# A change to a kernel

A Trainium2 kernel in Tile. Each change is traced through the code before it is run; then its result is given, and at the end why.

## The inputs

From the reference program:

~~~python
D_MODEL = 1024
BATCH = 1
SEQ = 1024
DEPTH = 1
CHUNK = 64
MIX_WIDTH = D_MODEL
POOL_WIDTH = D_MODEL // 2
POOL_GROUPS = 4
POOL_GROUP_DIM = POOL_WIDTH // POOL_GROUPS
POOL_WINDOWS = (2, 4, 8, 16)
GDN_WIDTH = MIX_WIDTH - POOL_WIDTH
GDN_HEADS = 4
GDN_HEAD_DIM = GDN_WIDTH // GDN_HEADS
CONV_WIDTH = 4
D_FF = 4 * D_MODEL
EPS = 1e-6
IN_WIDTH = POOL_WIDTH + 4 * GDN_WIDTH + 2 * GDN_HEADS
kernel_name = "hybrid_pool_gdn_trunk"
_drawn_inputs = setup_inputs
def setup_inputs(seed: int = 0) -> dict:
    key = jax.random.key(seed)
    ks = jax.random.split(key, 16)
    nrm = jax.random.normal
    H, Dh = GDN_HEADS, GDN_HEAD_DIM
    x = nrm(ks[0], (BATCH, SEQ, D_MODEL), jnp.float32)
    norm_mix = 1.0 + 0.02 * nrm(ks[1], (DEPTH, D_MODEL), jnp.float32)
    w_in = nrm(ks[2], (DEPTH, D_MODEL, IN_WIDTH), jnp.float32) * D_MODEL ** -0.5
    conv_w = nrm(ks[3], (DEPTH, CONV_WIDTH, 3 * GDN_WIDTH), jnp.float32) * CONV_WIDTH ** -0.5
    w_pool = nrm(ks[4], (DEPTH, POOL_GROUPS, POOL_GROUP_DIM, POOL_GROUP_DIM), jnp.float32) * POOL_GROUP_DIM ** -0.5
    pool_scale = 1.0 + 0.1 * nrm(ks[5], (DEPTH, POOL_WIDTH), jnp.float32)
    a_log = jnp.log(jax.random.uniform(ks[6], (DEPTH, H), jnp.float32, 1.0, 16.0))
    dt = jnp.exp(jax.random.uniform(ks[7], (DEPTH, H), jnp.float32, math.log(1e-3), math.log(1e-1)))
    dt_bias = dt + jnp.log(-jnp.expm1(-dt))
    gdn_norm = 1.0 + 0.02 * nrm(ks[8], (DEPTH, Dh), jnp.float32)
    w_out = nrm(ks[9], (DEPTH, MIX_WIDTH, D_MODEL), jnp.float32) * MIX_WIDTH ** -0.5
    norm_mlp = 1.0 + 0.02 * nrm(ks[10], (DEPTH, D_MODEL), jnp.float32)
    w_up = nrm(ks[11], (DEPTH, D_MODEL, D_FF), jnp.float32) * D_MODEL ** -0.5
    w_down = nrm(ks[12], (DEPTH, D_FF, D_MODEL), jnp.float32) * D_FF ** -0.5
    norm_final = 1.0 + 0.02 * nrm(ks[13], (D_MODEL,), jnp.float32)
    return {"x": x, "norm_mix": norm_mix, "w_in": w_in, "conv_w": conv_w, "w_pool": w_pool,
            "pool_scale": pool_scale, "a_log": a_log, "dt_bias": dt_bias, "gdn_norm": gdn_norm,
            "w_out": w_out, "norm_mlp": norm_mlp, "w_up": w_up, "w_down": w_down,
            "norm_final": norm_final}
def setup_inputs(seed=0):
    import zlib
    import numpy as np
    out = dict(_drawn_inputs(seed))
    spreads = {}
    factors = {'norm_mix': 3.284,
     'gdn_norm': 20.044,
     'norm_mlp': 11.431,
     'norm_final': 20.313,
     'pool_scale': 2.874}
    for name, (base, spread) in spreads.items():
        noise = np.random.default_rng([zlib.crc32(name.encode()), seed]).standard_normal(out[name].shape)
        drawn = base * np.exp(spread * noise) if base else spread * noise
        out[name] = __import__('jax').numpy.asarray(drawn.astype(out[name].dtype))
    for name, factor in factors.items():
        out[name] = (out[name] * factor).astype(out[name].dtype)
    return out
~~~

## The kernel

This version passes the check below. Parts that the changes do not touch are left out, as marked.

~~~python
from contextlib import ExitStack
import concourse.bass as bass
import concourse.tile as tile
from concourse import mybir
from concourse._compat import with_exitstack
F32 = mybir.dt.float32
F32R = mybir.dt.float32r
F16 = mybir.dt.float16
AF = mybir.ActivationFunctionType
ALU = mybir.AluOpType
PSUM = bass.MemoryType.PSUM
P = 128
D = 1024
S = 1024
FF = 4096
KT = D // P
NT = S // P
NH = 4
HALF = 512
CH = HALF // P
EPS = 1e-6
@with_exitstack
def hybrid_trunk(ctx, tc, x, norm_mix, w_in, conv_w, w_pool, pool_scale, a_log, dt_bias,
                 gdn_norm, w_out, norm_mlp, w_up, w_down, norm_final, out):
    nc = tc.nc
    V, A, G, T = nc.vector, nc.scalar, nc.gpsimd, nc.tensor
# ... lines 27 to 40 left out
    x2, out2 = x[0], out[0]
    w_in2, w_out2, w_up2, w_down2 = w_in[0], w_out[0], w_up[0], w_down[0]
    def opened(**kw):
        c = tc.tile_pool(**kw)
        return c, c.__enter__()
    def close(c):
        c.__exit__(None, None, None)
    const = ctx.enter_context(tc.tile_pool(name="const", bufs=1))
    ws = ctx.enter_context(tc.tile_pool(name="ws", bufs=2))
    big = ctx.enter_context(tc.tile_pool(name="big", bufs=9))
    psa = ctx.enter_context(tc.tile_pool(name="psa", bufs=2, space=PSUM))
    def acc_bank():
        return psa.tile([P, HALF], F32, name="acc", tag="acc")
    def big_tile(nm, shape, dt=F32):
        return big.tile([P] + shape, dt, name=nm, tag="big")
    xin = {}
    def load_x(i):
        xin[i] = []
        for j in range(2):
            t = big_tile("xin", [2, D])
            for e in range(2):
                r0 = (CH * i + 2 * j + e) * P
                nc.sync.dma_start(out=t[:, e, :], in_=x2[r0:r0 + P, :])
            xin[i].append(t)
    ident = const.tile([P, P], F32, name="ident")
    G.memset(ident, 1.0)
    G.affine_select(ident, ident, pattern=[[-1, P]], compare_op=ALU.is_equal, fill=0.0, base=0, channel_multiplier=1)
    mhalf = const.tile([P, 4], F32, name="mhalf")
    G.memset(mhalf, -0.5)
    gpc, gp = opened(name="gp", bufs=1, side="right")
    psgc, psg = opened(name="psg", bufs=6, space=PSUM)
    upc, upp = opened(name="up", bufs=1)
    cvc, cvp = opened(name="cv", bufs=2, side="right")
    def turned(nm, *srcs):
        n = sum(src.shape[0] for src in srcs)
        rows = cvp.tile([n, P], F32, name=f"r{nm}", tag="cy")
        r0 = 0
        for src in srcs:
            nc.sync.dma_start(out=rows[r0:r0 + src.shape[0]], in_=src)
            r0 += src.shape[0]
        return rows, const.tile([P, n], F32, name=nm)
    def turn_rows(rows, cols):
        n = cols.shape[-1]
        pc = work_bank()
        T.transpose(pc[:, :n], rows, ident[:n, :n])
        A.copy(cols, pc[:, :n])
    def work_bank():
        return psg.tile([P, HALF], F32, name="bank", tag="bank")
# ... lines 89 to 91 left out
    last = {}
    def split_w(src, shape, eng, hp=None, ht="wh", lt="wl", bufs=5, rp=None, rbufs=3):
        raw = (rp or ws).tile(shape, F32, name="raw", tag="raw", bufs=rbufs)
        last["load"] = nc.sync.dma_start(out=raw, in_=src)
        hp = hp or ws
        hi = hp.tile(shape, F32R, name=ht, tag=ht, bufs=bufs)
        lo = hp.tile(shape, F32R, name=lt, tag=lt, bufs=bufs)
        A.copy(hi, raw)
        eng.tensor_tensor(lo, raw, hi.bitcast(F32), op=ALU.subtract)
        return hi, lo
    def mm3(acc, wh, wl, mh, ml, first, last, goes_on=False):
        T.matmul(acc, wh, mh, first, False, goes_on)
        T.matmul(acc, wh, ml, False, False, goes_on)
        T.matmul(acc, wl, mh, False, last, goes_on)
    def mm3_steps(acc, wh, wl, mh, ml, first, last):
        T.matmul(acc, wh, mh, start=first, stop=False)
        yield
        T.matmul(acc, wh, ml, start=False, stop=False)
        yield
        T.matmul(acc, wl, mh, start=False, stop=last)
        yield
    def rsqrt(s):
        n = s.shape[-1]
        last["rsqrt"] = G.tensor_tensor(s, s, mhalf[:, :n], op=ALU.pow)
    def rms_rstd(src, junk, st):
        A.activation(junk, src, AF.Square, accum_out=st)
        V.tensor_scalar(st, st, 1.0 / D, EPS, op0=ALU.mult, op1=ALU.add)
        rsqrt(st)
    def rms_tokens(src, xn):
        st = ws.tile([P, 1], F32, name="st", tag="st", bufs=4)
        rms_rstd(src, xn, st)
        V.tensor_scalar(xn, src, st, None, op0=ALU.mult)
    def turn(xs, k, pt, js=range(4)):
        for j in js:
            T.transpose(pt[:, j * P:(j + 1) * P], xs[j][:, k * P:(k + 1) * P], ident)
    def weigh(pt, k, hi, lo, nw):
        A.activation(hi, pt, AF.Copy, scale=nw[:, k:k + 1])
        last["lo"] = V.scalar_tensor_tensor(lo, pt, nw[:, k:k + 1], hi, op0=ALU.mult, op1=ALU.subtract)
    def u_part(i, q):
        return [upp.tile([P, 4, HALF], F32R, name=f"u{m}{i}", tag=f"u{m}", bufs=2) for m in "hl"]
    def norm_u(i):
        xs = []
        for j in range(2):
            xn = big_tile("xn", [2, D])
            for e in range(2):
                rms_tokens(xin[i][j][:, e, :], xn[:, e, :])
                xs.append(xn[:, e, :])
# ... lines 139 to 141 left out
    banks = [acc_bank() if k < 2 else work_bank() for k in range(KT)]
    for j in range(4):
        for k in range(KT):
            turn(xs, k, banks[k], [j])
    for q in range(2):
        th, tl = u_part(0, q)
        for k in range(4):
            weigh(banks[4 * q + k], 4 * q + k, th[:, k, :], tl[:, k, :], nmix)
            u[0][0].append(th[:, k, :])
            u[0][1].append(tl[:, k, :])
    wv = w_in2.rearrange("(k p) c -> p k c", p=P)
    def in_weights(col, eng):
        return [split_w(wv[:, 2 * b:2 * b + 2, col:col + 256], [P, 2, 256], eng) for b in range(4)]
    first_weights = in_weights(512 + 512, G)
    ready = ExitStack()
    for what in ("load", "rsqrt", "lo"):
        ready.enter_context(tc.issue_after(last[what].ins))
    rows, cols = turned("cols", conv_w[0].rearrange("i (t p) -> (i t) p", p=P),
                        pool_scale[0].rearrange("(k p) -> k p", p=P), gdn_norm,
                        norm_mlp[0].rearrange("(k p) -> k p", p=P))
    pscale, gnorm, nmlp = cols[:, 48:52], const.tile([P, 1], F32, name="gnorm"), cols[:, 53:61]
    alog_b = const.tile([P, NH], F32, name="alog_b")
# ... lines 164 to 172 stand in the diff
    V.tensor_scalar(alog_b, alog_b, -1.0, None, op0=ALU.mult)
# ... lines 174 to 197 stand in the diff
        G.memset(m3[:, :, b:2 * b], -1.0)
        G.affine_select(m3, m3, pattern=[[-2 * b, nb], [0, 2 * b]], compare_op=ALU.is_ge, fill=0.0, base=0,
                        channel_multiplier=1)
# ... lines 201 to 213 stand in the diff
        flags[name] = T.now + after
    def start(g):
        strands.append([g, T.now])
    def advance():
        for st in strands:
            if isinstance(st[1], str):
                if st[1] not in flags:
                    continue
                st[1] = flags[st[1]]
            if st[1] <= T.now:
                try:
                    r = next(st[0])
                    st[1] = r if isinstance(r, str) else T.now + r
                except StopIteration:
                    strands.remove(st)
                return True
        return False
    def run(dense):
        for r in dense:
            until = T.now + (r if isinstance(r, float) else 0.0)
            while T.now < until or isinstance(r, str) and not flags.get(r, T.now + 1) <= T.now:
                if not advance():
                    T.now += 0.1
            while advance():
                pass
    def finish():
        while strands:
            if not advance():
                T.now += 0.1
# ... lines 243 to 249 stand in the diff
            T.matmul(pa[:16], wab[:, k, :], lo[k], start=False, stop=(k == KT - 1))
        abT = cvp.tile([16, HALF], F32, name="abT", tag="cy")
        A.copy(abT, pa[:16])
        yield 1.5
# ... lines 254 to 262 stand in the diff
        beta, kds, egl, eg, neg = (small(nm, keep=True) for nm in ("beta", "kds", "egl", "eg", "neg"))
        V.tensor_tensor(ga, ab[:, :, 0:4], dtb_b.unsqueeze(1).broadcast_to(sm), op=ALU.add)
        V.tensor_scalar(gs, ga, -1.0, None, op0=ALU.mult)
        V.tensor_tensor(gs, ga, gs, op=ALU.max)
        A.activation(ge, gs, AF.Exp, scale=-1.0)
        V.tensor_scalar(gu, ge, 1.0, None, op0=ALU.add)
        V.tensor_scalar(gs, gu, -1.0, None, op0=ALU.add)
        V.tensor_tensor(gs, ge, gs, op=ALU.subtract)
        V.reciprocal(gr, gu)
        V.tensor_tensor(gs, gs, gr, op=ALU.mult)
        A.activation(gu, gu, AF.Ln)
        V.tensor_tensor(gu, gu, gs, op=ALU.add)
        V.tensor_scalar(ga, ga, 0.0, None, op0=ALU.max)
        V.tensor_tensor(ga, ga, gu, op=ALU.add)
        V.tensor_tensor(ga, ga, alog_b.unsqueeze(1).broadcast_to(sm), op=ALU.mult)
        V.tensor_copy(g_hi, ga)
        V.tensor_tensor(g_lo, ga, g_hi, op=ALU.subtract)
        A.activation(ge, ab[:, :, 4:8], AF.Exp, scale=-1.0)
        V.tensor_scalar(ge, ge, 1.0, None, op0=ALU.add)
        V.reciprocal(beta, ge)
        yield 6.0
        pg = work_bank()
        n = CH * NH
        for o, w in ((0, u_r), (n, ones_r), (2 * n, upto_r)):
            for first, g in ((True, g_hi), (False, g_lo)):
                T.matmul(pg[:, o:o + n], w, g.rearrange("p c h -> p (c h)"), start=first, stop=not first)
        A.activation(kds, pg[:, 0:n].rearrange("p (c h) -> p c h", h=NH), AF.Exp)
        V.tensor_tensor(kds, kds, beta, op=ALU.mult)
        A.activation(egl, pg[:, n:2 * n].rearrange("p (c h) -> p c h", h=NH), AF.Exp)
        A.activation(eg, pg[:, 2 * n:3 * n].rearrange("p (c h) -> p c h", h=NH), AF.Exp)
        V.tensor_scalar(neg, eg, -1.0, None, op0=ALU.mult)
        res[i] = g_hi, g_lo, beta, kds, egl, eg, neg
        done(f"gates{i}", 1.5)
    def conv_silu(i, acc, t, dst):
        cr = cvp.tile([P, 3 + HALF], F32, name="cr", tag="cr")
        if i == 0:
            V.memset(cr[:, 0:3], 0.0)
        else:
            V.tensor_copy(cr[:, 0:3], chalo[:, t, :])
        A.copy(cr[:, 3:], acc)
        if i == 0:
            V.tensor_copy(chalo[:, t, :], cr[:, HALF:HALF + 3])
        cy = cvp.tile([P, HALF], F32, name="cy", tag="cy")
        tap = [cols[:, e * 12 + t:e * 12 + t + 1] for e in range(4)]
        A.activation(cy, acc, AF.Copy, scale=tap[3])
        for e in range(3):
            V.scalar_tensor_tensor(cy, cr[:, e:e + HALF], tap[e], cy, op0=ALU.mult, op1=ALU.add)
        A.activation(dst, cy, AF.Tanh, scale=0.5)
        V.scalar_tensor_tensor(dst, dst, 1.0, cy, op0=ALU.add, op1=ALU.mult)
    def pool_group(i, acc, g, dst):
        w = 2 << g
        W = 16 + HALF
        pr = cvp.tile([P, W], F32, name="pr", tag="cr")
        if i == 0:
            V.memset(pr[:, 0:16], 0.0)
        else:
            V.tensor_copy(pr[:, 0:16], phalo[:, g, :])
        A.copy(pr[:, 16:], acc)
        if i == 0:
            V.tensor_copy(phalo[:, g, :], pr[:, HALF:HALF + 16])
        cur, n = pr, 1
        while n < w:
            nxt = cvp.tile([P, W], F32, name="nxt", tag="cy")
            V.tensor_copy(nxt[:, 0:n], cur[:, 0:n])
            V.tensor_tensor(nxt[:, n:], cur[:, n:], cur[:, :W - n], op=ALU.add)
# ... lines 328 to 334 stand in the diff
            o = 32
        V.scalar_tensor_tensor(pr[:, o:], cur[:, o:], 1.0 / w, pr[:, o:], op0=ALU.mult, op1=ALU.subtract)
        wr = cvp.tile([P, P], F32, name="wr", tag="wr", bufs=1)
        nc.sync.dma_start(out=wr, in_=w_pool[0, g])
        wgh = cvp.tile([P, P], F32R, name="wgh", tag="wgh", bufs=1)
        wgl = cvp.tile([P, P], F32R, name="wgl", tag="wgl", bufs=1)
        V.tensor_copy(wgh, wr)
        V.tensor_tensor(wgl, wr, wgh, op=ALU.subtract)
        ph = cvp.tile([P, HALF], F32R, name="ph", tag="ph", bufs=1)
        pl = cvp.tile([P, HALF], F32R, name="pl", tag="pl", bufs=1)
        A.copy(ph, pr[:, 16:])
        V.tensor_tensor(pl, pr[:, 16:], ph, op=ALU.subtract)
        yield 8.0 + g
        pp = work_bank()
        mm3(pp, wgh, wgl, ph, pl, True, True)
        A.activation(dst, pp, AF.Copy, scale=pscale[:, g:g + 1])
        done(f"p{i}{g}", 1.5)
    qT, kT, vT, zT, pT = {}, {}, {}, {}, {}
    COL = {"q": (512, qT), "k": (1024, kT), "v": (1536, vT), "z": (2048, zT), "p": (0, pT)}
    def project(i, what, eng, between=None):
        c0, dst = COL[what]
        hi, lo = u[i]
        dst[i] = big_tile(f"{what}T", [NH, HALF])
        for j in range(2):
# ... lines 359 to 361 left out
            wt = first_weights if i == 0 and what == "k" and j == 0 else in_weights(col, eng)
            acc = [acc_bank(), acc_bank()]
            for q in range(2):
                if i == 1 and what == "k" and j == 0:
                    yield f"u1{q}"
                for t in range(2):
                    for k in range(4 * q, 4 * q + 4):
                        wh, wl = (m[:, k % 2, t * P:(t + 1) * P] for m in wt[k // 2])
                        yield from mm3_steps(acc[t], wh, wl, hi[k], lo[k], k == 0, k == KT - 1)
                    if q == 0:
                        continue
                    h = 2 * j + t
                    d = dst[i][:, h, :]
                    if what == "p":
                        start(pool_group(i, acc[t], h, d))
                    elif what == "z":
                        A.activation(d, acc[t], AF.Tanh, scale=0.5)
                        V.scalar_tensor_tensor(d, d, 1.0, acc[t], op0=ALU.add, op1=ALU.mult)
                    else:
                        conv_silu(i, acc[t], "qkv".index(what) * 4 + h, d)
                if i == 0 and what == "p" and j == 1:
                    done(f"u0{q}")
        done(f"{what}{i}", 6.0)
# ... lines 385 to 387 left out
    hs = [P, NH, P]
    def bc(m):
        return m.unsqueeze(1).broadcast_to(hs)
    def bcol(m):
        return m.unsqueeze(2).broadcast_to(hs)
    def flat(m):
        return m.rearrange("p h c -> p (h c)")
    def gt(nm, bufs=1, dt=F32, shape=hs, tag=None):
        return gp.tile(shape, dt, name=nm, tag=tag or nm, bufs=bufs)
    def bank():
        return work_bank().rearrange("p (h c) -> p h c", h=NH)
    def mm(acc, lhsT, rhs, start=True, stop=True):
        for h in range(NH):
            T.matmul(acc[:, h, :], lhsT[:, h, :], rhs[:, h, :], start=start, stop=stop)
    def tr(acc, src):
        for h in range(NH):
            T.transpose(acc[:, h, :], src[:, h, :], ident)
    def squares(src, acc):
        junk = gt("junk", dt=F16, shape=[P, P])
        for h in range(NH):
            A.activation(junk, src[:, h, :], AF.Square, accum_out=acc[:, h:h + 1])
    def of_half(m, c):
        return m[c // CH][:, :, (c % CH) * P:(c % CH + 1) * P]
    def prepare(c, r):
        g_hi, g_lo, beta, kds, egl, eg, neg = (m[:, c % CH, :] for m in gts[c // CH])
        rh, rl = gt("rh", dt=F32R), gt("rl", dt=F32R)
        for dst, gg in ((rh, g_hi), (rl, g_lo)):
            for h in range(NH):
                A.activation(dst[:, h, :], upto, AF.Copy, scale=gg[:, h:h + 1].bitcast(F32))
        yield 2.0 * SLACK
        pd, pk = bank(), bank()
        T.matmul(pd, u_r, flat(rh), start=True, stop=False)
        T.matmul(pd, u_r, flat(rl), start=False, stop=True)
# ... lines 421 to 423 left out
        G.tensor_tensor(dec, dec, bc(upto), op=ALU.mult)
        ds = gt("ds", tag="rh")
        G.tensor_tensor(ds, dec, bc(ident), op=ALU.subtract)
        rk = gt("rk", 2, shape=[P, NH])
        squares(pk, rk)
        V.tensor_scalar(rk, rk, 4 * EPS, None, op0=ALU.add)
        rsqrt(rk)
        kn = gt("kn")
        V.tensor_tensor(kn, pk, bcol(rk), op=ALU.mult)
        yield KHOP
        pn = bank()
        tr(pn, kn)
        knT = gt("knT", 2)
        A.copy(knT, pn)
        kd = gt("kd", 2)
        G.tensor_tensor(kd, kn, bcol(kds), op=ALU.mult)
        yield 1.2 * SLACK
        pm = bank()
        mm(pm, knT, knT)
        m = gt("m")
        for h in range(NH):
            V.scalar_tensor_tensor(m[:, h, :], pm[:, h, :], beta[:, h:h + 1], ds[:, h, :], op0=ALU.mult, op1=ALU.mult)
        m1, m2 = gt("m1", 2, F16), gt("m2", 2, F16)
        V.tensor_copy(m1, m)
        G.tensor_tensor(m2, m, m1, op=ALU.subtract)
        V.tensor_tensor(m1, m1, bc(ident_h), op=ALU.add)
# ... lines 450 to 460 left out
        at = gt("at", 2)
# ... lines 462 to 468 left out
    def invert(c, r):
# ... lines 470 to 472 left out
        V.tensor_tensor(b0, m1, bc(lev[0]), op=ALU.mult)
        V.tensor_tensor(tt, b0, bc(ident_h), op=ALU.add)
        yield 1.0 * SLACK
        pt = bank()
# ... lines 477 to 480 left out
        for l in range(1, 7):
            bl = gt("bl", 2, F16)
# ... lines 483 to 488 left out
            pt, ptt = bank(), bank()
# ... lines 490 to 498 left out
    def correct(c, r):
# ... lines 500 to 505 left out
        V.tensor_tensor(ee, bc(ident), pe, op=ALU.subtract)
        yield 1.0 * SLACK
        p1 = bank()
        mm(p1, ee, tt)
        hh = gt("hh", dt=F16)
        V.tensor_tensor(hh, p1, tt, op=ALU.add)
# ... lines 512 to 519 left out
        V.tensor_tensor(ti, p2, tt, op=ALU.add)
        v = gt("v")
        A.activation(v, pv, AF.Copy, scale=0.5)
# ... lines 523 to 525 left out
    def scan(c, r):
# ... lines 527 to 536 left out
        py = bank()
# ... lines 538 to 566 left out
        on = po if old is not None else gt("on", tag="w")
        V.tensor_tensor(on, po, bcol(so), op=ALU.mult)
        done(f"scan{c}", 1.0)
        yield 4.0 * SLACK
        pt = bank()
        tr(pt, on)
        A.activation(of_half(qT, c), pt, AF.Copy, scale=gnorm)
# ... lines 574 to 604 left out
    def second_u(xs):
        for q in range(2):
            yield f"u0{q}"
            th, tl = u_part(1, q)
            for k in range(4):
                pt = work_bank()
# ... lines 611 to 617 left out
    ht, pools = [], {}
# ... lines 619 to 632 left out
    def out_split(t):
        i, cs = t // CH, (t % CH) * P
        mh = pools["mo"].tile([P, KT, P], F32R, name="mh", tag="mh")
        ml = pools["mo"].tile([P, KT, P], F32R, name="ml", tag="ml")
        for o, src in ((0, pT), (4, qT)):
            A.copy(mh[:, o:o + 4, :], src[i][:, :, cs:cs + P])
            V.tensor_tensor(ml[:, o:o + 4, :], src[i][:, :, cs:cs + P], mh[:, o:o + 4, :], op=ALU.subtract)
        return mh, ml
    def out_proj(t, n, wt, bank, parts=None):
        mh, ml = parts or out_split(t)
        acc = bank()
        for k in range(KT):
            wh, wl = wt[k]
            yield from mm3_steps(acc, mh[:, k, :], ml[:, k, :], wh, wl, k == 0, k == KT - 1)
        hsl = ht[t][:, n * HALF:(n + 1) * HALF]
        V.tensor_tensor(hsl, acc, hsl, op=ALU.add)
    def gated(ts):
        for t in ts:
# ... lines 651 to 655 left out
    def late_cols():
        yield 4.0
        turn_rows(rows, cols)
        V.tensor_scalar(gnorm, cols[:, 52:53], 0.5, None, op0=ALU.mult)
    def conv_done():
        for g in range(NH):
            yield f"p1{g}"
        close(cvc)
        pools["moc"], pools["mo"] = opened(name="mo", bufs=2, side="right")
        start(gated(range(CH)))
    def dense():
        start(late_cols())
        yield from project(0, "k", G)
# ... lines 669 to 677 left out
        yield from project(1, "k", G)
        start(gates(1, *u[1], gts))
        yield from project(1, "q", G)
        yield from project(1, "v", G)
        yield from project(1, "p", G)
        yield from project(1, "z", G, conv_done)
        yield "g0"
        parts = out_split(0)
        wt[0] = wout_weights(0, range(4))
        close(upc)
        pools["woc"], pools["wo"] = opened(name="wo", bufs=2)
        wt[0] += wout_weights(0, range(4, KT))
        load_h(0)
        for n in range(2):
            if n:
                wt[1] = wout_weights(1, range(KT))
            for t in range(CH):
                if not n:
                    yield f"g{t}"
                yield from out_proj(t, n, wt[n], acc_bank, parts)
                parts = None
        load_h(1)
        start(gated(range(CH, NT - 1)))
        for t in range(CH, NT - 1):
            yield f"g{t}"
            yield from out_proj(t, 1, wt[1], acc_bank)
    def norm_v(i, j):
        xn = big_tile("xn2", [2, D])
        for e in range(2):
            rms_tokens(ht[CH * i + 2 * j + e], xn[:, e, :])
# ... lines 708 to 712 left out
    close(pools["moc"])
    close(gpc)
    pools["moc"], pools["mo"] = opened(name="mo2", bufs=2)
    parts = out_split(NT - 1)
    TH, TL = {}, {}
    u2c, u2p = opened(name="u2", bufs=1, side="right", reuse_waits="tile")
    ub = [P, 4, HALF]
    for i in (1, 2):
        TH[i], TL[i] = (u2p.tile(ub, F32R, name=f"t{m}{i}") for m in "hl")
    R = {21: u2p.tile(ub, F32, name="r21", tag="r21"), 11: big_tile("r11", [4, HALF])}
    w2c, w2p = opened(name="w2", bufs=4, side="right", reuse_waits="tile")
    def whole(g):
        for _ in g:
            pass
    def turn_first(xs):
        for k in range(KT):
            pt = acc_bank() if k < 2 else work_bank()
            turn(xs, k, pt)
            i, j = (1, k) if k < 4 else (2, k - 4)
            weigh(pt, k, TH[i][:, j, :], TL[i][:, j, :], nmlp)
            A.activation(R[11 if k < 4 else 21][:, j, :], pt, AF.Copy, scale=nmlp[:, k:k + 1])
    turn_first(xs)
    whole(out_proj(NT - 1, 1, wt[1], acc_bank, parts))
    wt[0] = [split_w(wov[:, k, :HALF], [P, HALF], V, *((w2p, "w2h", "w2l", 4, w2p, 6) if k >= 4 else (None, "wh", "wl", 5)))
             for k in range(KT)]
    whole(out_proj(4, 0, wt[0], work_bank))
    whole(out_proj(5, 0, wt[0], work_bank))
    ys = norm_v(1, 0)
    whole(out_proj(6, 0, wt[0], work_bank))
    whole(out_proj(7, 0, wt[0], work_bank))
    ys += norm_v(1, 1)
    close(pools["moc"])
# ... lines 745 to 758 stand in the diff
            pt = acc_bank() if k < 2 else work_bank()
            turn(ys, k, pt)
            j = k % 4
            A.activation(R[12 if k < 4 else 22][:, j, :], pt, AF.Copy, scale=nmlp[:, k:k + 1])
            if k < 4:
                V.tensor_tensor(R[11][:, j, :], R[12][:, j, :], R[11][:, j, :], op=ALU.subtract)
            else:
                V.tensor_tensor(R[2][:, j, :], R[22][:, j, :], R[11][:, j, :], op=ALU.subtract)
                G.tensor_tensor(R[12][:, j, :], R[22][:, j, :], R[12][:, j, :], op=ALU.subtract)
                G.tensor_tensor(R[21][:, j, :], R[21][:, j, :], R[2][:, j, :], op=ALU.subtract)
        for i, r in ((6, 2), (7, 12), (5, 11), (4, 21), (3, 22)):
            TH[i] = (big_tile(f"th{i}", [4, HALF], F32R) if i in (5, 4) else
                     u2p.tile(ub, F32R, name="th3", tag="r21") if i == 3 else u3(f"th{i}", F32R))
            TL[i] = big_tile("tl3", [4, HALF], F32R) if i == 3 else u3(f"tl{i}", F32R)
            for j in range(4):
                A.copy(TH[i][:, j, :], R[r][:, j, :])
                V.tensor_tensor(TL[i][:, j, :], R[r][:, j, :], TH[i][:, j, :].bitcast(F32), op=ALU.subtract)
    def split(src, shape, hp, ht, lt, bufs):
        hi = hp.tile(shape, F32R, name=ht, tag=ht, bufs=bufs)
        lo = hp.tile(shape, F32R, name=lt, tag=lt, bufs=bufs)
        A.copy(hi, src)
        V.tensor_tensor(lo, src, hi.bitcast(F32), op=ALU.subtract)
        return hi, lo
    raws, tmp, made2 = {}, {}, set()
    def up_load(p):
        raws[p] = big_tile("wu", [KT, 256])
        nc.sync.dma_start(out=raws[p], in_=wuv[:, :, p * 256:(p + 1) * 256])
    def up_ready(p, i):
        r = raws[p]
        a11, a12, a21, a22 = r[:, :4, :P], r[:, 4:, :P], r[:, :4, P:], r[:, 4:, P:]
        if i == 1:
            G.tensor_tensor(a21, a21, a22, op=ALU.add)
        if i == 6:
            G.tensor_tensor(a11, a21, a11, op=ALU.subtract)
        src = {1: a11, 2: a12, 3: a12, 4: a22, 5: a21, 6: a11, 7: a11}[i]
        if i == 7:
            G.tensor_tensor(a11, a22, a11, op=ALU.subtract)
        out = split(src, [P, 4, P], ws, "wh", "wl", 5)
        made2.add((p, i))
# ... lines 798 to 807 stand in the diff
            m[{1: "a", 6: "b", 5: "c"}[i]] = work_bank()
        acc = m[{1: "a", 2: "a", 6: "b", 7: "b", 4: "b", 5: "c", 3: "c"}[i]]
        for j in range(4):
# ... lines 811 to 835 stand in the diff
        order += [(p, i) for i in (1, 6, 2, 7, 5, 4, 3)]
    LEAD = 2
    first = {}
    for n, e in enumerate(order):
        if e != "turn" and e[0] not in first:
            first[e[0]] = n
    ready = {}
    todo = [e for e in order if e != "turn"]
    loaded = done_n = 0
    def get_ready(upto):
        nonlocal done_n, loaded
        while done_n < min(upto, len(todo)):
            p, i = todo[done_n]
            while loaded <= min(p + 1, NPAIR - 1):
                up_load(loaded)
                loaded += 1
            ready[(p, i)] = up_ready(p, i)
            done_n += 1
    used = 0
    for e in order:
        if e == "turn":
            turn_second(ys)
            continue
        get_ready(used + 1 + LEAD)
        up_product(*e, ready.pop(e))
        used += 1
# ... lines 862 to 965 stand in the diff
_OUTS = [((1, 1024, 1024), 'float32')]
def kernel(**inputs):
    import numpy as _np
    import concourse.bacc as _bacc
    import concourse.tile as _tile
    from concourse import mybir as _mybir
    from concourse.bass_utils import run_bass_kernel_spmd as _run
    nc = _bacc.Bacc("TRN2", target_bir_lowering=False, num_devices=1)
    arrays, args = {}, []
    for name in _INS:
        a = _np.ascontiguousarray(inputs[name])
        arrays[f"in_{name}_dram"] = a
        args.append(nc.dram_tensor(f"in_{name}_dram", a.shape, _mybir.dt.from_np(a.dtype), kind="ExternalInput").ap())
    for i, (shape, dtype) in enumerate(_OUTS):
        dt = _mybir.dt.from_np(_np.dtype(dtype))
        args.append(nc.dram_tensor(f"out_{i}_dram", shape, dt, kind="ExternalOutput").ap())
    with _tile.TileContext(nc, schedule_with_timeline_sim=True) as tc:
# ... lines 983 to 986 left out
~~~

## The check

Each version is built for the chip and then run in the instruction-level simulator with its race detector on. The run must end, and the outputs must be finite and agree with the reference within bounds. A version can fail by a data race, a semaphore race, a deadlock, NaN or inf, wrong values, a read of memory that it has not written, or a refusal by the build. The simulator fills memory that was never written with NaN and refuses most reads of bytes that still belong to an earlier tile. Tile gives a tile its slot at its first write; tiles of one tag take their slots in the order in which the code first writes them, while other ready work may be reordered; a deadlock over slots is found when the kernel is built. The race detector takes semaphore waits and drains, with what follows from them, as order. Queue order serves between TensorE's matmuls and transposes, except in the row-tile case below; on another engine it does not order a compute instruction's write after an earlier compute instruction's read, whatever the distance. It also counts as data races, when nothing orders them, two engines on one PSUM bank and 32-partition quadrant, reads included; two matmuls from different row tiles of one tiling mode into one bank and quadrant; and two Pool instructions in which different Q7 cores both read or both write the same 16 partitions, the cores being counted from each operand's start partition. A wait on an engine's compute instruction covers its earlier compute instructions. Most reads of SBUF or PSUM bytes last written under another tensor's name are refused, padding included.

## Change 1, to the kernel above

~~~diff
--- before.py
+++ after.py
@@ -164,9 +164,9 @@
     dtb_b = const.tile([P, NH], F32, name="dtb_b")
     nc.sync.dma_start(out=alog_b, in_=a_log.broadcast_to([P, NH]))
     nc.sync.dma_start(out=dtb_b, in_=dt_bias.broadcast_to([P, NH]))
-    wab_r = const.tile([P, KT, 8], F32, name="wab_r")
+    wab_r = gp.tile([P, KT, 8], F32, name="wab_r")
     nc.sync.dma_start(out=wab_r, in_=w_in2[:, 2560:2568].rearrange("(k p) c -> p k c", p=P))
-    wab = const.tile([P, KT, 16], F32R, name="wab")
+    wab = gp.tile([P, KT, 16], F32R, name="wab")
     V.tensor_copy(wab[:, :, 0:8], wab_r)
     V.tensor_tensor(wab[:, :, 8:16], wab_r, wab[:, :, 0:8], op=ALU.subtract)
     A.activation(alog_b, alog_b, AF.Exp)
@@ -174,24 +174,24 @@
     low_t = cvp.tile([P, P], F32, name="low_t", tag="cy")
     G.memset(low_t, 1.0)
     G.affine_select(low_t, low_t, pattern=[[-1, P]], compare_op=ALU.is_gt, fill=0.0, base=0, channel_multiplier=1)
-    u_r = const.tile([P, P], F32R, name="u_r")
+    u_r = gp.tile([P, P], F32R, name="u_r")
     V.tensor_copy(u_r, low_t)
     ones_f = cvp.tile([P, P], F32, name="ones_f", tag="cy")
     G.memset(ones_f, 1.0)
-    ones_r = const.tile([P, P], F32R, name="ones_r")
+    ones_r = gp.tile([P, P], F32R, name="ones_r")
     V.tensor_copy(ones_r, ones_f)
-    ones_c = const.tile([P, 1], F32, name="ones_c")
+    ones_c = gp.tile([P, 1], F32, name="ones_c")
     G.memset(ones_c, 1.0)
-    ident_h = const.tile([P, P], F16, name="ident_h")
+    ident_h = gp.tile([P, P], F16, name="ident_h")
     V.tensor_copy(ident_h, ident)
-    upto = const.tile([P, P], F32, name="upto")
+    upto = gp.tile([P, P], F32, name="upto")
     V.tensor_tensor(upto, ones_f, low_t, op=ALU.subtract)
-    upto_r = const.tile([P, P], F32R, name="upto_r")
+    upto_r = gp.tile([P, P], F32R, name="upto_r")
     V.tensor_copy(upto_r, upto)
     lev = []
     for l in range(7):
         b = 1 << l
-        m = const.tile([P, P], F16, name=f"lev{l}")
+        m = gp.tile([P, P], F16, name=f"lev{l}")
         nb = P // (2 * b)
         m3 = m.rearrange("p (n q) -> p n q", q=2 * b)
         G.memset(m3[:, :, 0:b], 0.0)
@@ -201,13 +201,13 @@
         G.affine_select(m3, m3, pattern=[[2 * b, nb], [0, 2 * b]], compare_op=ALU.is_gt, fill=0.0, base=b,
                         channel_multiplier=-1)
         lev.append(m)
-    cnt_i = const.tile([P, 16], mybir.dt.int32, name="cnt_i")
+    cnt_i = gp.tile([P, 16], mybir.dt.int32, name="cnt_i")
     G.iota(cnt_i, pattern=[[1, 16]], base=1, channel_multiplier=0)
-    rcnt = const.tile([P, 16], F32, name="rcnt")
+    rcnt = gp.tile([P, 16], F32, name="rcnt")
     V.tensor_copy(rcnt, cnt_i)
     V.reciprocal(rcnt, rcnt)
-    chalo = const.tile([P, 12, 3], F32, name="chalo")
-    phalo = const.tile([P, NH, 16], F32, name="phalo")
+    chalo = gp.tile([P, 12, 3], F32, name="chalo")
+    phalo = gp.tile([P, NH, 16], F32, name="phalo")
     ready.close()
     flags, strands = {}, []
     def done(name, after=0.0):
@@ -243,7 +243,7 @@
     sm = [P, CH, NH]
     def gates(i, hi, lo, res):
         def small(nm, dt=F32, keep=False):
-            return const.tile(sm, dt, name=f"{nm}{i}" if keep else nm, tag=f"{nm}{i}" if keep else nm)
+            return gp.tile(sm, dt, name=f"{nm}{i}" if keep else nm, tag=f"{nm}{i}" if keep else nm)
         pa = work_bank()
         for k in range(KT):
             T.matmul(pa[:16], wab[:, k, :], hi[k], start=(k == 0), stop=False)
@@ -254,9 +254,9 @@
         pa = work_bank()
         for c in range(CH):
             T.transpose(pa[:, c * 16:(c + 1) * 16], abT[:, c * P:(c + 1) * P], ident[:16, :16])
-        ab2 = const.tile([P, CH, 16], F32, name="ab2", tag="ab2")
+        ab2 = gp.tile([P, CH, 16], F32, name="ab2", tag="ab2")
         A.copy(ab2, pa[:, :CH * 16].rearrange("p (c e) -> p c e", e=16))
-        ab = const.tile([P, CH, 8], F32, name="ab", tag="ab")
+        ab = gp.tile([P, CH, 8], F32, name="ab", tag="ab")
         V.tensor_tensor(ab, ab2[:, :, 0:8], ab2[:, :, 8:16], op=ALU.add)
         ga, gr, ge, gu, gs = small("ga"), small("gr"), small("ge"), small("gu"), small("gs")
         g_hi, g_lo = small("g_hi", F32R, True), small("g_lo", F32R, True)
@@ -328,7 +328,7 @@
             cur, n = nxt, 2 * n
         o = 16
         if i == 0:
-            hd = const.tile([P, 16], F32, name="hd", tag="gr")
+            hd = gp.tile([P, 16], F32, name="hd", tag="gr")
             V.tensor_scalar(hd, rcnt, 1.0 / w, None, op0=ALU.max)
             V.tensor_tensor(hd, hd, cur[:, 16:32], op=ALU.mult)
             V.tensor_tensor(pr[:, 16:32], hd, pr[:, 16:32], op=ALU.subtract)
@@ -745,14 +745,13 @@
     close(pools["woc"])
     close(w2c)
     u3c, u3p = opened(name="u3", bufs=1, side="right", reuse_waits="tile")
-    u3 = lambda nm, dt: u3p.tile(ub, dt, name=nm, tag="u3", bufs=7)
+    u3 = lambda nm, dt: u3p.tile(ub, dt, name=nm, tag="u3", bufs=6)
     R[12], R[22], R[2] = (u3(f"r{n}", F32) for n in (12, 22, 2))
-    cpc, cp = opened(name="cp", bufs=2, reuse_waits="tile")
+    cpc, cp = opened(name="cp", bufs=9, reuse_waits="tile")
     hdp = ctx.enter_context(tc.tile_pool(name="hd", bufs=1, space=bass.MemoryType.DRAM))
-    NPAIR, BQ = FF // 256, 4
-    NB = NPAIR // BQ
-    hd = [hdp.tile([P, 4, BQ, HALF], F32, name=f"hd{b}") for b in range(NB)]
-    H11, H12, H21, H22 = range(4)
+    NPAIR = FF // 256
+    NS = NPAIR // 2
+    hd = [{i: hdp.tile([P, 2, HALF], F32, name=f"hd{s}_{i}") for i in range(1, 8)} for s in range(NS)]
     wuv = w_up2.rearrange("(k p) f -> p k f", p=P)
     def turn_second(ys):
         for k in range(KT):
@@ -798,10 +797,25 @@
         if i in (2, 6) and {(p, 2), (p, 6)} <= made2:
             G.tensor_tensor(a12, a12, a11, op=ALU.subtract)
         return out
-    def hidden(p, c, src, dst):
+    def keep(p, i, t):
+        nc.sync.dma_start(out=hd[p // 2][i][:, p % 2, :], in_=t)
+    def hidden(src, dst):
         A.activation(dst, src, AF.Relu)
         A.activation(dst, dst, AF.Square)
-        nc.sync.dma_start(out=hd[p // BQ][:, c, p % BQ, :], in_=dst)
+    def c_tile(nm):
+        return cp.tile([P, HALF], F32, name=nm, tag="c")
+    def combine(p):
+        m = tmp.pop(p)
+        h11, h21, h22, h12 = m["h11"], m["p1"], m["u3"], m["u2"]
+        s1, s2, s4 = c_tile("s1"), c_tile("s2"), c_tile("s4")
+        V.tensor_tensor(s1, h12, h22, op=ALU.add)
+        keep(p, 5, s1)
+        V.tensor_tensor(s2, s1, h11, op=ALU.subtract)
+        keep(p, 6, s2)
+        V.tensor_tensor(h12, h11, h12, op=ALU.subtract)
+        keep(p, 7, h12)
+        V.tensor_tensor(s4, h21, s2, op=ALU.subtract)
+        keep(p, 3, s4)
     def up_product(p, i, w):
         m = tmp.setdefault(p, {})
         if i in (1, 6, 5):
@@ -811,25 +825,30 @@
             mm3(acc, w[0][:, j, :], w[1][:, j, :], TH[i][:, j, :], TL[i][:, j, :], i in (1, 6, 5) and j == 0, j == 3,
                 i not in (1, 6, 5))
         if i == 1:
-            m["p1"] = cp.tile([P, HALF], F32, name="p1", tag="c")
+            m["p1"] = c_tile("p1")
             A.copy(m["p1"], acc)
         elif i == 2:
-            hidden(p, H11, acc, cp.tile([P, HALF], F32, name="h11", tag="c"))
+            m["h11"] = c_tile("h11")
+            hidden(acc, m["h11"])
+            keep(p, 1, m["h11"])
         elif i == 6:
             m["u2"] = ws.tile([P, HALF], F32, name="u2", tag="raw", bufs=3)
             V.tensor_tensor(m["u2"], acc, m["p1"], op=ALU.add)
         elif i == 7:
-            m["u3"] = ws.tile([P, HALF], F32, name="u3", tag="raw", bufs=3)
+            m["u3"] = c_tile("u3") if p == 1 else ws.tile([P, HALF], F32, name="u3", tag="raw", bufs=3)
             V.tensor_tensor(m["u3"], acc, m["p1"], op=ALU.add)
         elif i == 5:
             V.tensor_tensor(m["u3"], acc, m["u3"], op=ALU.add)
-            hidden(p, H22, m["u3"], m["u3"])
+            hidden(m["u3"], m["u3"])
+            keep(p, 4, m["u3"])
         elif i == 4:
             V.tensor_tensor(m["p1"], acc, m["p1"], op=ALU.add)
-            hidden(p, H21, m["p1"], m["p1"])
+            hidden(m["p1"], m["p1"])
+            keep(p, 2, m["p1"])
         else:
             V.tensor_tensor(m["u2"], acc, m["u2"], op=ALU.add)
-            hidden(p, H12, m["u2"], m["u2"])
+            hidden(m["u2"], m["u2"])
+            combine(p)
     order = [(0, 1), (1, 1), (0, 2), (1, 2), "turn"]
     order += [(0, 6), (1, 6), (0, 7), (1, 7), (0, 5), (1, 5), (0, 4), (1, 4), (0, 3), (1, 3)]
     for p in range(2, NPAIR):
@@ -862,104 +881,103 @@
     close(cpc)
     close(u3c)
     close(u2c)
-    abc, abp = opened(name="ab", bufs=8, side="right", reuse_waits="tile")
-    spc, sp = opened(name="sp", bufs=2, side="right", reuse_waits="tile")
-    nfc, nf = opened(name="nf", bufs=1, reuse_waits="tile")
+    wrc, wr = opened(name="wr", bufs=4, side="right", reuse_waits="tile")
+    xrc, xr = opened(name="xr", bufs=4, side="right", reuse_waits="tile")
+    nfc, nf = opened(name="nf", bufs=1, side="right", reuse_waits="tile")
+    spc, sp = opened(name="sp", bufs=3, side="right", reuse_waits="tile")
+    w2c, w2 = opened(name="wr2", bufs=4, reuse_waits="tile")
+    pair2 = [P, 2, HALF]
     nfin = nf.tile([P, D], F32, name="nfin")
-    nc.sync.dma_start(out=nfin, in_=norm_final.rearrange("(o n) -> o n", o=1).broadcast_to([P, D]))
-    n_ab = 0
-    def block_tile(nm):
-        nonlocal n_ab
-        n_ab += 1
-        if (n_ab - 1) % 13 < 5:
-            return big_tile(nm, [BQ, HALF])
-        return abp.tile(ub, F32, name=nm, tag="ab")
-    blocks = {}
-    def block_load(b, which):
-        bl = blocks.setdefault(b, {})
-        wdv = w_down2[b * BQ * 256:(b + 1) * BQ * 256].rearrange("(q e p) n -> e p q n", q=BQ, e=2)
-        for nm in which:
-            t = bl[nm] = block_tile(nm)
-            if nm[0] == "a":
-                src = hd[b][:, {"a11": H11, "a12": H21, "a21": H12, "a22": H22}[nm]]
-            else:
-                e, n = int(nm[1]) - 1, int(nm[2]) - 1
-                src = wdv[e][:, :, n * HALF:(n + 1) * HALF]
-            nc.sync.dma_start(out=t, in_=src)
-    def sums(b, s, what):
-        r = {k: v[:, 2 * s:2 * s + 2, :] for k, v in blocks[b].items()}
-        for o, x, y, op in what:
-            G.tensor_tensor(r[o], r[x], r[y], op=getattr(ALU, op))
-    SUMS = {2: [("a21", "a21", "a22", "add"), ("b12", "b12", "b11", "subtract")],
-            5: [("a11", "a21", "a11", "subtract"), ("b12", "b22", "b12", "subtract")],
-            6: [("a12", "a12", "a11", "subtract")],
-            3: [("a11", "a22", "a11", "subtract"), ("b11", "b12", "b11", "subtract")],
-            7: [("b21", "b21", "b12", "subtract")]}
-    OPS = {1: ("a11", "b11"), 2: ("a12", "b21"), 3: ("a12", "b22"), 4: ("a22", "b21"), 5: ("a21", "b12"),
-           6: ("a11", "b12"), 7: ("a11", "b11")}
-    def down_ready(b, i, s):
-        r = blocks[b]
-        ops = [r[nm][:, 2 * s:2 * s + 2, :] for nm in OPS[i]]
-        if b == 0 and i == 1:
-            parts = [[split(o[:, q, :], [P, HALF], ws, "wh", "wl", 5) for o in ops] for q in range(2)]
-            out = [(*parts[q][0], *parts[q][1]) for q in range(2)]
-        else:
-            (sh, sl), (th, tl) = (split(o, [P, 2, HALF], sp, f"{m}h", f"{m}l", 2) for o, m in zip(ops, "st"))
-            out = [(sh[:, q, :], sl[:, q, :], th[:, q, :], tl[:, q, :]) for q in range(2)]
-        sums(b, s, SUMS.get(i, ()))
-        return out
+    wdv = w_down2.rearrange("(s q e p) n -> s e p q n", s=NS, q=2, e=2)
+    LOADS = {1: (11,), 2: (21,), 6: (22,), 5: (12, 11), 7: (22, 12), 3: (22,), 4: (21,)}
+    kept, raw_x, raw_w = [], {}, {}
+    def down_load(i, s):
+        w = raw_w[(i, s)] = []
+        for n, blk in enumerate(LOADS[i]):
+            t = (wr if n == 0 else w2).tile(pair2, F32, name="w", tag="w")
+            e, c = blk // 10 - 1, blk % 10 - 1
+            nc.sync.dma_start(out=t, in_=wdv[s][e][:, :, c * HALF:(c + 1) * HALF])
+            w.append(t)
+        x = raw_x[(i, s)] = xr.tile(pair2, F32, name="x", tag="x")
+        nc.sync.dma_start(out=x, in_=hd[s][i])
+    def down_ready(i, s):
+        x, w = raw_x.pop((i, s)), raw_w.pop((i, s))
+        t = w[0]
+        if i == 5:
+            if s % 2 == 0:
+                kept.append(big_tile("kept", [4, HALF]))
+            t = kept[s // 2][:, 2 * (s % 2):2 * (s % 2) + 2, :]
+            V.tensor_tensor(t, w[0], w[1], op=ALU.subtract)
+        elif i == 6:
+            t = kept[s // 2][:, 2 * (s % 2):2 * (s % 2) + 2, :]
+            V.tensor_tensor(t, w[0], t, op=ALU.subtract)
+        elif i == 7:
+            V.tensor_tensor(t, w[0], w[1], op=ALU.subtract)
+        elif i == 4:
+            V.tensor_tensor(t, kept[s // 2][:, 2 * (s % 2):2 * (s % 2) + 2, :], w[0], op=ALU.subtract)
+        if (i, s) == (1, 0):
+            parts = [[split(o[:, q, :], [P, HALF], ws, "wh", "wl", 5) for o in (x, t)] for q in range(2)]
+            return [(*parts[q][0], *parts[q][1]) for q in range(2)]
+        (sh, sl), (th, tl) = (split(o, pair2, sp, f"{m}h", f"{m}l", 3) for o, m in ((x, "s"), (t, "t")))
+        return [(sh[:, q, :], sl[:, q, :], th[:, q, :], tl[:, q, :]) for q in range(2)]
     TARGET = {1: (0, 0), 6: (0, 1), 7: (1, 1), 4: (1, 0), 2: (0, 0), 5: (1, 1), 3: (0, 1)}
     chains = {}
-    def down_product(b, i, s, ops):
-        if s == 0 and i in (1, 2, 5):
-            for t in range(4):
-                bank = acc_bank() if i != 1 and t < 2 else work_bank()
-                chains[("a" if i == 1 else "b", t)] = bank
-        for t in range(4):
-            acc = chains[("a" if i in (1, 6, 7, 4) else "b", t)]
-            ts = slice(t * P, (t + 1) * P)
-            for q in range(2):
-                sh, sl, th, tl = ops[q]
-                mm3(acc, sh[:, ts], sl[:, ts], th, tl, i in (1, 2, 5) and s == 0 and q == 0, s == 1 and q == 1,
-                    i not in (1, 2, 5))
-            if s == 1:
-                m, n = TARGET[i]
-                hsl = ht[CH * m + t][:, n * HALF:(n + 1) * HALF]
-                V.tensor_tensor(hsl, acc, hsl, op=ALU.add)
-                if b == NB - 1 and i in (3, 7, 4):
-                    final(CH * m + t, [0, 1] if i == 3 else [1] if i == 7 else [0], i != 7)
-    outs = {}
+    def down_sums(i, t, sets, first, last):
+        acc = chains[("a" if i in (1, 6, 7, 4) else "b", t)]
+        ts = slice(t * P, (t + 1) * P)
+        units = [u for ops in sets for u in ops]
+        for n, (sh, sl, th, tl) in enumerate(units):
+            mm3(acc, sh[:, ts], sl[:, ts], th, tl, first and i in (1, 2, 5) and n == 0, last and n == len(units) - 1,
+                not (first and i in (1, 2, 5)))
+        if last:
+            m, n = TARGET[i]
+            hsl = ht[CH * m + t][:, n * HALF:(n + 1) * HALF]
+            V.tensor_tensor(hsl, acc, hsl, op=ALU.add)
+            if i in (3, 7, 4):
+                final(CH * m + t, [0, 1] if i == 3 else [1] if i == 7 else [0], i != 7)
+    stats = {}
     def final(t, ns, last):
-        if t not in outs:
-            o = abp.tile([P, 2, D], F32, name="o", tag="ab") if t % 2 == 0 else outs[t - 1][0]
-            st = nf.tile([P, 2], F32, name="stf", tag="stf", bufs=8)
-            outs[t] = o, st
-        o, st = outs[t][0][:, t % 2, :], outs[t][1]
+        if t not in stats:
+            stats[t] = nf.tile([P, 2], F32, name="stf", tag="stf", bufs=8)
+        st = stats[t]
         for n in ns:
             sl = slice(n * HALF, (n + 1) * HALF)
-            A.activation(o[:, sl], ht[t][:, sl], AF.Square, scale=1.0 / 32, accum_out=st[:, n:n + 1])
-            (V if n and t < CH else G if t < CH or n else V).tensor_tensor(o[:, sl], ht[t][:, sl], nfin[:, sl], op=ALU.mult)
+            junk = nf.tile([P, HALF], F32, name="junk", tag="junk", bufs=2)
+            A.activation(junk, ht[t][:, sl], AF.Square, scale=1.0 / 32, accum_out=st[:, n:n + 1])
+            V.tensor_tensor(ht[t][:, sl], ht[t][:, sl], nfin[:, sl], op=ALU.mult)
         if last:
             V.scalar_tensor_tensor(st[:, 0:1], st[:, 0:1], EPS, st[:, 1:2], op0=ALU.add, op1=ALU.add)
             rsqrt(st[:, 0:1])
-            V.tensor_scalar(o[:, :HALF], o[:, :HALF], st[:, 0:1], None, op0=ALU.mult)
-            nc.sync.dma_start(out=out2[t * P:(t + 1) * P, :HALF], in_=o[:, :HALF])
-            A.activation(o[:, HALF:], o[:, HALF:], AF.Copy, scale=st[:, 0:1])
-            nc.sync.dma_start(out=out2[t * P:(t + 1) * P, HALF:], in_=o[:, HALF:])
-    FIRST, REST = ("a11", "b11", "a12", "b21", "a21"), ("a22", "b12", "b22")
-    block_load(0, FIRST + REST)
-    todo = [(b, i, s) for b in range(NB) for i in (1, 2, 5, 6, 3, 7, 4) for s in range(2)]
-    ready = [down_ready(*todo[0])]
-    for n, e in enumerate(todo):
-        if n + 1 < len(todo):
-            b, i, s = todo[n + 1]
-            if i == 6 and s == 0 and b < NB - 1:
-                block_load(b + 1, FIRST + REST)
-            ready.append(down_ready(b, i, s))
-        down_product(*e, ready.pop(0))
+            V.tensor_scalar(ht[t][:, :HALF], ht[t][:, :HALF], st[:, 0:1], None, op0=ALU.mult)
+            nc.sync.dma_start(out=out2[t * P:(t + 1) * P, :HALF], in_=ht[t][:, :HALF])
+            A.activation(ht[t][:, HALF:], ht[t][:, HALF:], AF.Copy, scale=st[:, 0:1])
+            nc.sync.dma_start(out=out2[t * P:(t + 1) * P, HALF:], in_=ht[t][:, HALF:])
+    todo = [(i, s) for i in (1, 2, 5, 6, 7, 3, 4) for s in range(NS)]
+    ready, n_loaded, n_made = {}, 0, 0
+    for n, (i, s) in enumerate(todo):
+        while n_loaded < min(n + 4, len(todo)):
+            down_load(*todo[n_loaded])
+            n_loaded += 1
+        if n == 8:
+            nc.sync.dma_start(out=nfin, in_=norm_final.rearrange("(o n) -> o n", o=1).broadcast_to([P, D]))
+        while n_made < min(n + 3, len(todo)):
+            ready[todo[n_made]] = down_ready(*todo[n_made])
+            n_made += 1
+        if s == 0 and i in (1, 2, 5):
+            for t in range(4):
+                chains[("a" if i == 1 else "b", t)] = acc_bank() if i != 1 and t < 2 else work_bank()
+        if (i, s) == (4, NS - 2):
+            continue
+        sets = [ready.pop((i, s))]
+        if (i, s) == (4, NS - 1):
+            sets.insert(0, ready.pop((i, s - 1)))
+        for t in range(4):
+            down_sums(i, t, sets, s == 0, s == NS - 1)
+    close(w2c)
+    close(spc)
     close(nfc)
-    close(spc)
-    close(abc)
+    close(xrc)
+    close(wrc)
     close(psgc)
 _INS = ['x', 'norm_mix', 'w_in', 'conv_w', 'w_pool', 'pool_scale', 'a_log', 'dt_bias', 'gdn_norm',
         'w_out', 'norm_mlp', 'w_up', 'w_down', 'norm_final']
~~~

### Trace

1. The hunks, in order.
 - 164–213: `wab_r`, `wab`, `u_r`, `ones_r`, `ones_c`, `ident_h`, `upto`, `upto_r`, the seven `lev` masks, `cnt_i`, `rcnt`, `chalo` and `phalo` move from `const` to `gp` (right side, bufs=1).
 - 243–262 and 328: the `small` tiles, `ab2`, `ab` and `hd` (tag "gr") move likewise.
 - 745: tag "u3" goes from 7 slots to 6, and `cp` from 2 to 9. The DRAM `hd` becomes one tile per (s, i), each [P, 2, HALF].
 - 798–835: `keep`, `c_tile` and `combine` are new. The up phase now stores the seven left operands. `u3` of p == 1 goes to tag "c".
 - 862–965: the down phase is rewritten with pools `wr`, `xr`, `nf`, `sp` and `w2`, `kept` tiles in `big`, order 1,2,5,6,7,3,4, and in-place `final` on `ht`.

2. Do the moved constants outlive their pool? `gp` opens before them and closes at `close(gpc)`. That comes after the `prepare` and `invert` strands, which use `upto`, `lev` and `ident_h`. In the printed lines after that close, only `ident`, `nmlp` (from `cols`) and `mhalf` are used, and these stay in `const`. `hd` with tag "gr" still shares its slot with `gr`, both [P,16] fp32 in bytes (CH*NH = 16). No printed `gt` tag equals "ga", "gr", "ge", "gu", "gs", "ab" or "ab2". Some `gt` lines are left out, and nothing is assumed about those.

3. Does the up phase still fit? The totals cannot be formed, but the differences can.
 - `cp` goes from 2*2048 = 4096 to 9*2048 = 18432 bytes, +14336.
 - `u3` loses one 4*512*4 = 8192 slot, leaving +6144.
 - `const` has shrunk by 256+512+512+512+32+256+512+512+1792+64+64+160+256 = 5440 bytes, then 19 small tiles of 64 = 1216, then 256+128. That is 7040 in all.
 - Net: 896 bytes less than the passing code.
 
 While `gp` is open the move is neutral.

4. Does the down phase fit? Before: `ab` 65536, `sp` 4*2*4096 = 32768, `nf` 4096+256, in all 102656. After: `wr`, `xr` and `w2` 16384 each, `sp` 4*3*4096 = 49152, `nf` 4096+4096+256, in all 106752. The growth of 4096 is below the 7040 freed in `const`.

5. Are six "u3" slots enough? The users, in order of first write, are r12, r22 and r2 in `turn_second`. The loop `for i, r in ((6, 2), (7, 12), (5, 11), (4, 21), (3, 22))` follows. There `TH[i]` comes from `u3` for i = 6 and 7, and `TL[i]` comes from `u3` for i = 6, 7, 5 and 4. That makes nine tiles: r12, r22, r2, th6, tl6, th7, tl7, tl5, tl4.
 - After `turn_second`'s first loop, three slots are held.
 - i=6: th6 and tl6 take slots four and five. R[2] has its last read here and is released.
 - i=7: th7 takes slot six and tl7 takes r2's. R[12] has its last read and is released.
 - i=5: TH[5] is big and tl5 takes r12's slot. Holders are now r22, th6, tl6, th7, tl7 and tl5: six of six.
 - i=4: TH[4] is big, but tl4 needs a seventh slot.

6. Can r22 be released first by reordering? Its last readers are the i=3 instructions, `A.copy(TH[3]..., R[22]...)` and the subtraction into TL[3]. TL[3] is a `big_tile`, but TH[3] is `u2p.tile(ub, F32R, name="th3", tag="r21")` in a pool with bufs=1, so it needs R[21]'s slot. R[21] is last read at i=4 by `V.tensor_tensor(TL[4]..., R[21]..., TH[4]..., subtract)`, the very instruction whose output has no slot. The chain closes on itself: tl4 waits for r22, r22 for th3, th3 for r21, and r21 for the write of tl4.

7. Could one of th6, tl6, th7, tl7 or tl5 be released instead? Each is read by its product for all sixteen p. The (p, 6) product of a later pair writes `m["u2"]` from tag "raw" with 3 slots. The `u2` tiles of p = 0 and p = 1 stay held until products (0,3) and (1,3) and `combine`. Those need TH[3]. With p=0 and p=1 holding two of three raw slots, (15, 6) cannot be reached. th7 and tl5 likewise feed pairs behind the same tiles. No other release breaks the ring. The former count of seven was exactly six lasting tiles plus r22. `reuse_waits="tile"` concerns taking over space and adds no eighth user or spare slot to the tag.

8. Is the `combine` algebra right? s1 = H12+H22, s2 = s1−H11, h12 becomes H11−H12, and s4 = H21−s2. With a12 = H21 and a21 = H12 these are the old operands of 5, 6, 7 and 3. Keys 1, 2 and 4 store H11, H21 and H22, as `OPS` had them.

9. Is the right-hand algebra right? 5: b12−b11. 6: T = b22−(b12−b11), written in place in `kept`. 7: b22−b12. 3: b22. These match. For 4 the old SUMS entry `("b21", "b21", "b12", "subtract")` gave b21−T. The new line `V.tensor_tensor(t, kept[...], w[0], op=ALU.subtract)` gives T−b21. Chain "a" before product 4 holds a21·b11 + a22·T, so C21 = a21·b11 + a22·b21 requires adding a22·(b21−T). The matmuls only add, and `keep(p, 4, m["u3"])` stores a plain H22, not its negative. The lower-left output block would therefore be wrong, if the kernel ever ran.

10. PSUM in the down phase: chain "a" takes four `bank` banks. Chain "b" for product 2 takes two `acc` and two `bank`, and for 5 the same again after 2's sums are added to `ht`. The six `psg` slots hold 4+2, and the later two wait for product 2's adds, which precede them. No ring forms there.

11. Weighing: two faults stand. The sign in product 4 would show only in finished outputs. The shortage of one "u3" slot closes a ring of slot waits on any order of the ready work, and slot allocation is settled while the kernel is built, so it is met first. The space sums favour a build without an out-of-space refusal. The forecast is a deadlock over slots at tl4, with wrong values behind it should the allocator find a way through.

Verdict before the run: it deadlocks (chance of passing: 2 in 100).

### Result

The version deadlocked.

~~~text
DeadlockException: Deadlock detected!
Tile th3_6049 (needed by I-6051, InstTensorCopy from kernel.py::773) is waiting for a slot of tag 'r21' of pool 'u2' (bufs=1); all of that tag's slots are held by r21_5484.
Tile tl4_6040 (needed by I-6042, InstTensorTensor from kernel.py::774) is waiting for a slot of tag 'u3' of pool 'u3' (bufs=6); all of that tag's slots are held by r22_5784, th6_6009, th7_6019, tl5_6030, tl6_6010, tl7_6020.
Tile wh_6251 (needed by I-6253, InstTensorCopy from kernel.py::778) is waiting for a slot of tag 'wh' (without tag= or offset=, a tile's tag is its name) of pool 'ws' (bufs=5); all of that tag's slots are held by wh_6135, wh_6156, wh_6177, wh_6197, wh_6220.
If the tiles on a line above must be live at the same time, raise bufs= for their tag or give some of them another tag.
  line 1000, in kernel: with _tile.TileContext(nc, schedule_with_timeline_sim=True) as tc:
~~~

## Trying a fix

Steps 5 and 6 found this ring: the message's `tl4` waits on tag 'u3' (bufs=6), held by `r22`, `th6`, `th7`, `tl5`, `tl6` and `tl7`, while `th3` waits on 'r21'. Moving `r22` to the idle 'c' slots spares the seventh slot. Step 9's reversed sign is mended too.

~~~diff
--- before.py
+++ after.py
@@ -747,5 +747,5 @@
     u3c, u3p = opened(name="u3", bufs=1, side="right", reuse_waits="tile")
     u3 = lambda nm, dt: u3p.tile(ub, dt, name=nm, tag="u3", bufs=6)
-    R[12], R[22], R[2] = (u3(f"r{n}", F32) for n in (12, 22, 2))
+    R[12], R[2] = (u3(f"r{n}", F32) for n in (12, 2))
     cpc, cp = opened(name="cp", bufs=9, reuse_waits="tile")
     hdp = ctx.enter_context(tc.tile_pool(name="hd", bufs=1, space=bass.MemoryType.DRAM))
@@ -755,14 +755,17 @@
     wuv = w_up2.rearrange("(k p) f -> p k f", p=P)
     def turn_second(ys):
+        r22 = [c_tile("r22") for _ in range(4)]
+        def part(n, j):
+            return r22[j] if n == 22 else R[n][:, j, :]
         for k in range(KT):
             pt = acc_bank() if k < 2 else work_bank()
             turn(ys, k, pt)
             j = k % 4
-            A.activation(R[12 if k < 4 else 22][:, j, :], pt, AF.Copy, scale=nmlp[:, k:k + 1])
+            A.activation(part(12 if k < 4 else 22, j), pt, AF.Copy, scale=nmlp[:, k:k + 1])
             if k < 4:
                 V.tensor_tensor(R[11][:, j, :], R[12][:, j, :], R[11][:, j, :], op=ALU.subtract)
             else:
-                V.tensor_tensor(R[2][:, j, :], R[22][:, j, :], R[11][:, j, :], op=ALU.subtract)
-                G.tensor_tensor(R[12][:, j, :], R[22][:, j, :], R[12][:, j, :], op=ALU.subtract)
+                V.tensor_tensor(R[2][:, j, :], part(22, j), R[11][:, j, :], op=ALU.subtract)
+                G.tensor_tensor(R[12][:, j, :], part(22, j), R[12][:, j, :], op=ALU.subtract)
                 G.tensor_tensor(R[21][:, j, :], R[21][:, j, :], R[2][:, j, :], op=ALU.subtract)
         for i, r in ((6, 2), (7, 12), (5, 11), (4, 21), (3, 22)):
@@ -771,6 +774,6 @@
             TL[i] = big_tile("tl3", [4, HALF], F32R) if i == 3 else u3(f"tl{i}", F32R)
             for j in range(4):
-                A.copy(TH[i][:, j, :], R[r][:, j, :])
-                V.tensor_tensor(TL[i][:, j, :], R[r][:, j, :], TH[i][:, j, :].bitcast(F32), op=ALU.subtract)
+                A.copy(TH[i][:, j, :], part(r, j))
+                V.tensor_tensor(TL[i][:, j, :], part(r, j), TH[i][:, j, :].bitcast(F32), op=ALU.subtract)
     def split(src, shape, hp, ht, lt, bufs):
         hi = hp.tile(shape, F32R, name=ht, tag=ht, bufs=bufs)
@@ -915,5 +918,5 @@
             V.tensor_tensor(t, w[0], w[1], op=ALU.subtract)
         elif i == 4:
-            V.tensor_tensor(t, kept[s // 2][:, 2 * (s % 2):2 * (s % 2) + 2, :], w[0], op=ALU.subtract)
+            V.tensor_tensor(t, w[0], kept[s // 2][:, 2 * (s % 2):2 * (s % 2) + 2, :], op=ALU.subtract)
         if (i, s) == (1, 0):
             parts = [[split(o[:, q, :], [P, HALF], ws, "wh", "wl", 5) for o in (x, t)] for q in range(2)]
~~~

Eight tiles now pass through six "u3" slots, the two freed by `r2` and `r12` serving `tl5` and `tl4`. Tag "c" peaks at its nine: two `p1`, two `h11`, four `r22`, and `u3` of pair 1; `r22` is gone before `combine`. No pool grows. Product 4 adds a22 times (b21 - T). The remaining risk is the rewritten down phase, which has never run: its space, or a matmul group whose `stop` carries `goes_on`. Chance of passing: 77 in 100.

The patched version stopped with an error in the simulator.

~~~text
RuntimeError: Attempt to read from psum tensor bank_8479 but that data is in the middle of an accumulation group. 
~~~

### A second try, on top of the first

The slot deadlock is gone: the build ended, and the simulator now meets another fault that it hid. The message names a read of `bank_8479` inside an open accumulation group. `down_sums` opens a chain with `goes_on` False only at `first`, so at s = 0. For i in (1, 2, 5) every later s passes `not (first and i in (1, 2, 5))`, which is True, and that includes the matmul at s = 7 with `stop` True. The replaced `down_product` passed `i not in (1, 2, 5)`, so start and stop were both unflagged; `up_product` does the same for its openers. A flagged stop most likely leaves the group open, and `V.tensor_tensor(hsl, acc, hsl)` then reads it. The repair must close each group in the form that opened it, leaving the flag to the continuing products 6, 7, 4 and 3.

~~~diff
--- before.py
+++ after.py
@@ -932,5 +932,5 @@
         for n, (sh, sl, th, tl) in enumerate(units):
             mm3(acc, sh[:, ts], sl[:, ts], th, tl, first and i in (1, 2, 5) and n == 0, last and n == len(units) - 1,
-                not (first and i in (1, 2, 5)))
+                i not in (1, 2, 5))
         if last:
             m, n = TARGET[i]
~~~

Groups for i = 1, 2 and 5 now start at s = 0 and stop at s = 7 without the flag, so the adds into `ht` read closed groups. Products 6, 7, 4 and 3 continue on closed banks with the flag, as the old down phase did. No tile, slot or order changes. What remains is the rest of the down phase, not yet run: its values and races, where the recounted operands agree with the old ones. Chance of passing: 88 in 100.

The patched version passed the check.

The pass confirms that groups opened without `goes_on` and closed the same way satisfy the simulator; the patched version was not run on a chip. The `goes_on` edit changes only the group bookkeeping: the matmuls and their start and stop stay the same. Together, the edits cure the slot ring and give up no pool or slot of the change. No run tested the sign edit alone, and the run does not separate products 1, 2 and 5.

## Why change 1 failed

The rule, from the check's text: a tile waits at its first write until a slot of its tag is free. Before the change, seven slots covered six lasting tiles plus r22.

The first try's run showed a second fault, in the accounting of PSUM groups. The two runs bear out this rule: a group opened with `goes_on` False needs its stop with `goes_on` False too, before VectorE reads the bank. The printed lines do not define the flag, so its effect is inferred from the runs. The edit also cleared the flag on the matmuls between start and stop, so the runs do not show that the stop alone decides. The replaced `down_product` was protected because it passed `i not in (1, 2, 5)` throughout. By the Trainium skill's page on PSUM, the last-matmul flag has no observable effect on the hardware, so a group left open at its stop concerns the simulator's accounting. As far as `goes_on` does nothing else, the second try only quiets the check; the cure of the deadlock is the first try's move of `r22`.

On a chip. The build stops while the instructions are being ordered, so no program exists and nothing reaches a chip.

The trace in hindsight. The forecast was right, and by the real cause: steps 5 and 6 decided it.

Step 7 is false at "With p=0 and p=1 holding two of three raw slots". It is all three: `u2` of both pairs and `u3` of p=0, since only p == 1 uses `c_tile("u3")`, and `combine` reads them all. Its conclusion stands, more firmly.

Step 11 is false at "two faults stand". A third stood in `down_sums`, whose `not (first and i in (1, 2, 5))` also flagged the closing matmuls. Step 10 counted the banks and did not look at the groups.

Step 9's sign fault is real algebra, but the failing version was not run that far. The patched version forms b21−T and its outputs agreed with the reference. On the space sums of steps 3 and 4: the patched version, whose pools have the same sizes, did fit. Step 2 rested partly on left-out lines.

To carry over. When a change lowers `bufs` of a tag, list its tiles in first-write order with each one's last reader, and follow any last reader whose output itself waits for a slot, of this tag or of another. Count lasting tiles plus the temporaries whose last read is still to come. When a condition on a matmul group's flag changes, evaluate it at the closing matmul as well as at the opening one.
